# A change to a kernel

A Trainium2 kernel in raw Bass. Each change is traced through the code before it is run; then its result is given, and at the end why.

## The inputs

From the reference program:

~~~python
D_MODEL = 1024
BATCH = 1
SEQ = 256
DEPTH = 2
GRID_W = 64
CTX_LEN = 256
N_EVEN = (DEPTH + 1) // 2
N_ODD = DEPTH // 2
EPS = 1e-6
ROPE_HEAD_DIM = 64
ROPE_FREQS = ROPE_HEAD_DIM // 4
ROPE_BASE = 10000.0
SC_WIDTH = D_MODEL // 2
DA_HEADS = 4
DA_HEAD_DIM = ROPE_HEAD_DIM
DA_V_DIM = 2 * DA_HEAD_DIM
DA_QK_WIDTH = DA_HEADS * 2 * DA_HEAD_DIM
DA_WIDTH = DA_HEADS * DA_V_DIM
Q_BLOCK = 128
EVEN_SPLITS = (SC_WIDTH, 2 * SC_WIDTH, 3 * SC_WIDTH, 3 * SC_WIDTH + DA_QK_WIDTH, 3 * SC_WIDTH + 2 * DA_QK_WIDTH)
EVEN_IN = 3 * SC_WIDTH + 2 * DA_QK_WIDTH + DA_WIDTH
EVEN_OUT = SC_WIDTH + DA_WIDTH
POOL_WINDOWS = (2, 4, 8, 16)
POOL_RADII = tuple(w // 2 for w in POOL_WINDOWS)
POOL_GROUPS = 4
POOL_WIDTH = D_MODEL // 2
POOL_GROUP_DIM = POOL_WIDTH // POOL_GROUPS
RET_HEADS = 4
RET_QK_DIM = ROPE_HEAD_DIM
RET_V_DIM = 2 * RET_QK_DIM
RET_QK_WIDTH = RET_HEADS * RET_QK_DIM
RET_WIDTH = RET_HEADS * RET_V_DIM
RET_CHUNK = 128
ODD_OUT = POOL_WIDTH + RET_WIDTH
CHUNK = 64
def setup_inputs(seed=0):
    out = dict(first_inputs(seed))
    for name, value in second_inputs(seed + 1).items():
        if name != "x":
            out[name + "_2"] = value
    return out
def setup_inputs(seed=0):
    import zlib
    import numpy as np
    out = dict(_drawn_inputs(seed))
    spreads = {}
    factors = {'da_q_norm': 8.0,
     'da_k_norm': 8.0,
     'da_lq1': 8.0,
     'da_lk1': 8.0,
     'da_lq2': 8.0,
     'da_lk2': 8.0,
     'da_subln_g': 5.304,
     'pool_scale': 5.709,
     'ret_gn_g': 8.0,
     'ffn_conv_b': 8.0,
     'gdn_norm_w_2': 8.0,
     'hgrn_lb_logits_2': 8.0,
     'hgrn_norm_w_2': 8.0,
     'gla_w_gk2_2': 3.185,
     'gla_b_gk_2': 8.0,
     'gla_norm_w_2': 22.282}
    for name, (base, spread) in spreads.items():
        noise = np.random.default_rng([zlib.crc32(name.encode()), seed]).standard_normal(out[name].shape)
        drawn = base * np.exp(spread * noise) if base else spread * noise
        out[name] = __import__('jax').numpy.asarray(drawn.astype(out[name].dtype))
    for name, factor in factors.items():
        out[name] = (out[name] * factor).astype(out[name].dtype)
    return out
~~~

## The kernel

This version passes the check below. Parts that the changes do not touch are left out, as marked.

~~~python
import math
from contextlib import ExitStack, contextmanager
import numpy as np
import concourse.bass as bass
from concourse import mybir
from concourse.alu_op_type import AluOpType as ALU
F32 = mybir.dt.float32
F32R = mybir.dt.float32r
U32 = mybir.dt.uint32
ACT = mybir.ActivationFunctionType
AX_X = mybir.AxisListType.X
P = 128
D = 1024
KC = D // P
T = 256
TC = T // P
# ... lines 17 to 22 left out
SLOTS = 4
AHEAD = SLOTS - 1
# ... lines 25 to 31 stand in the diff
    at, n = {}, 0
    for name, width in (
# ... lines 34 to 36 left out
        ("gla_norm", 2), ("mix_g", 32), ("mix_b", 32), ("ffn_g", 32), ("ffn_b", 32),
    ):
# ... lines 39 to 44 stand in the diff
    def _of(self, who):
        return self.tally.setdefault(who, [0, 0, None, 0])
# ... lines 47 to 49 left out
    def inc(self, by=1):
        self._of("sent")[1] += by
        return self.sem, by
    def sent(self):
        return self.sem, self._value("sent") + self.ahead
    def due(self, who, n=1):
        self._of(who)[1] += n
        return self.sem, self._value(who) + self.ahead
    def free(self, who, n=1):
        self._of(who)[1] += n
        return self.sem, self._value(who)
    def seen(self, who, back=0):
        return self.sem, self._value(who) + self.ahead - back
@contextmanager
def repeat(eng, trips, *counts):
    with eng.Fori(0, trips) as i:
        for s, who, per in counts:
            t = s._of(who)
            t[0], t[1], t[2], t[3] = t[0] + t[1], 0, i, per
        yield i
    for s, who, per in counts:
        t = s._of(who)
        assert t[1] == per, (who, t, per)
        t[0], t[1], t[2] = t[0] + per * trips, 0, None
def build(nc, a, out, stop=None):
    with ExitStack() as ctx:
        def sb(name, shape, dt=F32):
# ... lines 77 to 80 left out
        def signal(name, ahead=0):
            s = Signal(ctx.enter_context(nc.semaphore(name)), ahead)
            signals.append(s)
            return s
        raw = sb("raw", [P, SLOTS, KC, P])
        w_hi = sb("w_hi", [P, SLOTS, KC, P], F32R)
        w_lo = sb("w_lo", [P, SLOTS, KC, P], F32R)
        X = sb("X", [P, KC, 2 * T])
        M = sb("M", [P, KC, T])
        R = sb("R", [P, 8, 512])
        W = sb("W", [P, 8, 512])
        VC, NV = vector_columns()
        vec = sb("vec", [P, NV])
        ident, ones, halves, swap = (sb(n, [P, P]) for n in ("ident", "ones", "halves", "swap"))
        rope_cos, rope_sin = sb("rope_cos", [P, T]), sb("rope_sin", [P, T])
        tri = sb("tri", [P, 2 * P])
        level_mask = sb("level_mask", [P, 2, LEVELS, P], U32)
        w_ba = sb("w_ba", [P, 2, KC, 16])
        w_gk = sb("w_gk", [P, KC, 16])
        w_gk2 = sb("w_gk2", [17, 512])
        pool_w = sb("pool_w", [P, 4, P])
        modv = sb("modv", [P, 2, 48, 2])
        modA = sb("modA", [P, 2, 2, KC, 2])
        silu_c = sb("silu_c", [P, KC, 2])
        small = sb("small", [P, 160])
        eps = sb("eps", [P, 2])
        credit = sb("credit", [P, 16])
        with nc.sbuf_tensor("Pj", [P, 24, 2 * T], F32) as Pj:
# ... lines 109 to 112 left out
        Xs = sb("Xs", [P, 2 * KC, 2 * T], F32R)
        hid = Fs[:, 0:22, :].rearrange("p c t -> p (c t)").rearrange("p (a c t) -> p a c t", a=2, t=T)
        work = W[:, 4:8, :].rearrange("p c (a t) -> p (c a) t", a=2)
        Xl = X[:, :, 0:T]
        P2 = Pj[:, :, :].rearrange("p c (a t) -> p (c a) t", a=2)
# ... lines 118 to 130 stand in the diff
        gemm_out = signal("gemm_out")
        gemm_taken = signal("gemm_taken", BANKS)
        dve_step = signal("dve_step")
# ... lines 134 to 136 left out
        mod_turned = signal("mod_turned")
        mod_ready = signal("mod_ready")
# ... lines 139 to 143 left out
        affine = signal("affine")
# ... lines 145 to 151 stand in the diff
        gn_sum = signal("gn_sum")
# ... lines 153 to 176 left out
        inv_done = signal("inv_done")
# ... lines 178 to 184 stand in the diff
        if stop:
            plan = plan[:[p[0] for p in plan].index(stop) + 1]
        runs, kinds = [], []
        for name, n, kind in plan:
# ... lines 189 to 191 left out
                runs[-1] += n
# ... lines 193 to 200 stand in the diff
                src = a[name]
                def load(chunk, part, slot, after):
                    if after is not None:
                        sp.wait_ge(after[0].sem, after[1])
                    blocks = PARTS[part] if down else KC
                    of = src[chunk] if isinstance(chunk, int) else src[bass.ds(chunk, 1)].rearrange("a p n -> p (a n)")
                    sp.dma_start(raw[:, slot, 0:blocks, :].rearrange("p k n -> p (k n)"),
                                 of[:, part * KC * P:(part * KC + blocks) * P]).then_inc(loaded[slot].sem, 16)
                def used(g):
                    if g < 0:
                        return None
                    return (gemm_out, g + 1) if kinds[g] == "raw" else (lo_ready, kinds[:g + 1].count("split"))
                per = 12 if down else SLOTS
# ... lines 214 to 219 stand in the diff
                        by, first = used(g)
                        load(i * 4 + t // 3 if down else i * per + t, t % 3 if down else 0, u % SLOTS, (by, i * per + first))
# ... lines 222 to 238 stand in the diff
            def begin(self):
                self.left, self.at = self.runs.pop(0), 0
# ... lines 241 to 245 left out
            def skip(self, n):
                self.at += n
                self.left -= n
        ahead = {"act": Ahead(), "dve": Ahead()}
# ... lines 250 to 270 left out
        act_counts = ((hi_ready, "sent", BANKS), *((loaded[s], "act", 16) for s in range(SLOTS)), (gemm_out, "act", BANKS),
                      (gemm_taken, "act", BANKS))
        dve_counts = ((lo_ready, "sent", BANKS), (hi_ready, "dve", BANKS), (gemm_out, "dve", BANKS), (gemm_taken, "dve", BANKS))
        def act_tile(act, tiles=1, wait=False):
            for _ in range(tiles):
                split_hi(act, ahead["act"].next())
                here = gemm_out.due("act")
            if wait:
                act.wait_ge(*here)
        def dve_tile(dve, tiles=1):
            for _ in range(tiles):
                split_lo(dve, ahead["dve"].next())
        def dve_pass(dve, tiles):
            with repeat(dve, tiles // SLOTS, *dve_counts):
                dve_tile(dve, SLOTS)
                gemm_out.due("dve", SLOTS)
                gemm_taken.due("dve", SLOTS)
            ahead["dve"].skip(tiles - SLOTS)
# ... lines 289 to 292 left out
        def pe_features(pe, tiles, n, ready=None):
            def tile(u, first):
                pe.wait_ge(*lo_ready.due("pe"))
                pe.wait_ge(*gemm_taken.free("pe"))
                for k in range(KC):
                    if first:
                        ready(k)
                    last = pe_block(gb[:, u % BANKS, 0:n], u % SLOTS, k, Xs[:, k, 0:n], Xs[:, KC + k, 0:n], k == 0, k == KC - 1)
                last.then_inc(*gemm_out.inc())
            peel = SLOTS if ready or tiles == SLOTS else 0
            for u in range(peel):
                tile(u, ready is not None and u == 0)
            if tiles > peel:
                with repeat(pe, (tiles - peel) // SLOTS, (gemm_out, "sent", SLOTS), (gemm_taken, "pe", SLOTS), (lo_ready, "pe", SLOTS)):
                    for u in range(SLOTS):
                        tile(u, False)
        def pe_tokens(pe, tiles, n):
            with repeat(pe, tiles // SLOTS, (gemm_out, "sent", SLOTS), (gemm_taken, "pe", SLOTS), (lo_ready, "pe", SLOTS)):
# ... lines 311 to 368 left out
        def act_squares(act, n, tiles, layer_norm=False):
# ... lines 370 to 393 left out
        def dve_split(dve, src, k, n, sig):
            link(dve, nc.vector.tensor_copy(Xs[:, k, 0:n], src))
            nc.vector.tensor_tensor(Xs[:, KC + k, 0:n], src, Xs[:, k, 0:n], ALU.subtract).then_inc(*sig.inc())
# ... lines 397 to 410 left out
        def pe_h(pe):
            def ready(k):
                pe.wait_ge(*h_ready.due("pe"))
            return ready
        def link(dve, ins):
            ins.then_inc(*dve_step.inc())
            dve.wait_ge(*dve_step.sent())
# ... lines 418 to 420 left out
        def dve_ln(dve, split=True):
# ... lines 422 to 430 left out
            def norm(m):
                nc.vector.tensor_tensor(work[:, m, :], work[:, m, :], W[:, 3, T:2 * T], ALU.mult).then_inc(*normed.inc())
            norm(0)
            norm(1)
            for m in range(KC):
                if m + 2 < KC:
# ... lines 437 to 453 stand in the diff
                gemm_taken.due("dve")
                if layer is None:
                    last = nc.vector.scalar_tensor_tensor(out=X[:, m, 0:T], in0=X[:, m, 0:T], scalar=DN_ALPHA,
                                                          in1=gb[:, m % BANKS, 0:T], op0=ALU.mult, op1=ALU.add)
                else:
                    for s in range(n // T):
                        cols = slice(s * T, (s + 1) * T)
                        last = nc.vector.scalar_tensor_tensor(out=X[:, m, cols], in0=gb[:, m % BANKS, cols],
                                                              scalar=modv[:, layer, part * KC + m, s:s + 1],
                                                              in1=X[:, m, cols], op0=ALU.mult, op1=ALU.add)
                        if s + 1 < n // T:
                            last.then_inc(*dve_step.inc())
                last.then_inc(*gemm_taken.inc())
                if tiles > 0:
                    dve_tile(dve)
        def dve_ffn(dve, layer, n, split=True):
            conv = layer is not None
            def pair(i):
                for u in range(2):
# ... lines 473 to 475 left out
                    if conv:
                        dve.wait_ge(*here)
                        at = lambda c: vec[:, bass.ds(i * 2 + (u + c), 1)] if not isinstance(i, int) else vec[:, j + c:j + c + 1]
# ... lines 479 to 507 left out
        def act_ffn(act, layer, n, split=True):
# ... lines 509 to 525 left out
        def act_keep(act, chunks, to, src, func=ACT.Identity):
            if func == ACT.Silu:
                use_table(SILU)
            with repeat(act, chunks // BANKS, *act_counts, (gemm_taken, "sent", BANKS)) as i:
                for u in range(BANKS):
                    act_tile(act, 1, wait=True)
                    gemm_taken.due("act")
                    nc.scalar.activation(to(i * BANKS + u), src(gb[:, u, :]), func).then_inc(*gemm_taken.inc())
            ahead["act"].skip(chunks - BANKS)
        def act_keep_tokens(act, tiles, n, to):
            per = n // P // 2
            with repeat(act, tiles // BANKS, *act_counts, (gemm_taken, "sent", BANKS)) as i:
# ... lines 538 to 555 left out
        def gn_act(act, items, scale, n, parts=1, ready=None):
# ... lines 557 to 594 left out
        def rope_pe(pe, src, i, wait):
            wait()
            pe.wait_ge(*roped.free("pe"))
            nc.tensor.matmul(free_banks[i % 2][:, 0:T], swap[:, :], src[:, 0:T], start=True, stop=True).then_inc(*turned.inc())
        def rope_dve(dve, src, i):
            dve.wait_ge(*turned.due("dve"))
            dve.wait_ge(*roped.sent())
# ... lines 602 to 648 stand in the diff
        E = Hn
        mixer_items0 = [(Pj[:, h, :], Pj[:, h, :], small[:, 8:9], None) for h in range(HR)]
# ... lines 651 to 691 left out
        def act_even(act):
# ... lines 693 to 701 left out
            def exps(u):
                act.wait_ge(*negmax.due("act"))
                n = 2 * T if UNITS[u][1] < 2 else T
                for m in range(2):
                    c = 16 + 2 * (u % 2) + m
                    last = nc.scalar.activation(E[:, 2 * (u % 2) + m, 0:n], gb[:, 2 * (u % 2) + m, 0:n], ACT.Exp,
                                                bias=small[:, c:c + 1], scale=0.125, accum_out=small[:, c + 4:c + 5])
                last.then_inc(*probs.inc())
            exps(0)
            for u, (h, b) in enumerate(UNITS):
# ... lines 712 to 715 left out
                nc.scalar.activation(E[:, 6 + u % 2, 0:n], mb[:, u % 2, 0:n], ACT.Identity).then_inc(*probs_kept.inc())
                if b == 3:
                    act.wait_ge(*head_out.due("act"))
                    nc.scalar.activation(Pj[:, h, :], free_banks[h % 2], ACT.Identity).then_inc(*head_kept.inc())
            act.wait_ge(*head_kept.sent())
# ... lines 721 to 727 stand in the diff
            link(dve, nc.vector.tensor_scalar(small[:, 8:9], vcol("subln"), 1.0 - LAM_INIT, None, ALU.mult))
            gn_dve(dve, qk_items, 2 * T, extra=lambda i: rope_dve(dve, Pj[:, i], i))
            for c in range(4):
# ... lines 731 to 733 left out
                tap = [vcol("sc_conv", 4 * t + c) for t in range(3)]
# ... lines 735 to 766 left out
        pool_mat = M[:, :, :].rearrange("p (a g) t -> p a g t", a=TC)
        wf, wb = Pj[:, 22:24, :], R[:, 6:8, :]
        ret_att = [Hn[:, 2 * s:2 * s + 2, :].rearrange("p c t -> p (c t)").rearrange("p (k t) -> p k t", t=T) for s in range(2)]
        pooled = Hn[:, 4:6, :].rearrange("p c t -> p (c t)").rearrange("p (g t) -> p g t", t=T)
# ... lines 771 to 776 stand in the diff
                pe.wait_ge(*gemm_taken.free("pe"))
                for k in range(KC):
                    if u == 0:
                        pe.wait_ge(*h_ready.due("pe"))
                    last = pe_block(gb[:, u, 0:n], u, k, Xs[:, k, 0:n], Xs[:, KC + k, 0:n], k == 0, k == KC - 1)
                last.then_inc(*gemm_out.inc())
# ... lines 783 to 820 left out
            def ready(k):
                pe.wait_ge(*(mix_ready.due("pe") if k < 4 else gn_applied.due("pe")))
            pe_out(pe, T, ready, T)
        def act_odd(act):
            alink(act, nc.scalar.activation(small[:, 48:56], vcol("decay", 0, 8), ACT.Exp))
            nc.scalar.activation(lg, small[:, 48:56], ACT.Identity, scale=-1.0).then_inc(*act_step.inc())
            for i in range(4):
                n = T if i < 2 else 2 * T
                act_tile(act, 1, wait=True)
                gemm_taken.due("act")
                nc.scalar.activation(Pj[:, i, 0:n], gb[:, i, 0:n], ACT.Identity).then_inc(*gemm_taken.inc())
# ... lines 832 to 837 stand in the diff
                nc.scalar.activation(wf, fwd, ACT.Exp, scale=lg[:, h:h + 1])
                nc.scalar.activation(wb, bwd, ACT.Exp, scale=lg[:, 4 + h:5 + h]).then_inc(*decay_exp.inc())
            decay_used.due("act")
            use_table(SILU)
            for i in range(4):
                act_tile(act, 1, wait=True)
# ... lines 844 to 852 left out
            for h in range(HR):
                act.wait_ge(*head_out.due("act"))
                nc.scalar.activation(M[:, 4 + h, :], mb[:, h % 2, 0:T], ACT.Identity).then_inc(*head_kept.inc())
            act.wait_ge(*head_kept.sent())
# ... lines 857 to 862 stand in the diff
                for z, mask in ((wf, fwd_mask), (wb, bwd_mask)):
                    nc.vector.tensor_tensor(z[:, 0, :], z[:, 0, :], mask, ALU.mult).then_inc(*dve_step.inc())
                dve.wait_ge(*dve_step.sent())
                nc.vector.tensor_tensor(Pj[:, 14 + 2 * h:16 + 2 * h, :], wf, wb, ALU.add).then_inc(*decay_used.inc())
# ... lines 867 to 902 left out
        e_last, beta_g = small[:, 0:8], small[:, 8:16]
        l2_items = [(P2[:, c, :], P2[:, c, :], P ** -0.5 if c < HG else 1.0, None) for c in range(2 * HG)]
# ... lines 905 to 917 stand in the diff
                last = nc.tensor.matmul(sbank[:, 64 + 8 * t:72 + 8 * t], tri[:, 0:P], g_tok[:, t, :], start=True, stop=True)
            pe.wait_ge(*gemm_taken.seen("pe"))
# ... lines 920 to 994 left out
            for g in range(2):
                pe.wait_ge(*act_a.due("pe"))
                pe.wait_ge(*dve_a.due("pe"))
                for h in quad(g):
                    to = gb[:, g, (h % 4) * P:(h % 4 + 1) * P]
# ... lines 1000 to 1003 left out
            for g in range(4):
# ... lines 1005 to 1007 left out
                for h in (2 * g, 2 * g + 1):
                    to = bank[:, (h % 2) * T:(h % 2 + 1) * T]
# ... lines 1010 to 1016 left out
        def head_items(mixer):
            gain = {"gdn0": vcol("gdn_norm", 0), "gdn1": vcol("gdn_norm", 1), "hgrn": vcol("hgrn_norm")}[mixer]
# ... lines 1019 to 1032 stand in the diff
            act.wait_ge(*dve_a.due("act"))
            alink(act, nc.scalar.activation(ln_t, soft, ACT.Exp, scale=-1.0))
            alink(act, nc.scalar.activation(ln_t, ln_t, ACT.Ln, bias=ones[:, 0:1]))
            nc.scalar.activation(e_small[:, 0, :], vcol("a_log", 8 * i, 8), ACT.Exp)
            nc.scalar.activation(beta, sbank[:, 0:32].rearrange("p (a c) -> p a c", a=2)[:, :, 0:8], ACT.Exp, scale=-1.0).then_inc(*act_a.inc())
# ... lines 1038 to 1056 left out
            for c, to, bank in ((0, v_new[0], gb), (1, state, mb), (2, v_new[1], gb)):
                for g in range(2):
                    act.wait_ge(*pe_a.due("act"))
                    nc.scalar.activation(to[:, 4 * g:4 * g + 4, :], bank[:, g, :].rearrange("p (h t) -> p h t", h=4), ACT.Identity).then_inc(*act_a.inc())
            for g in range(4):
                act.wait_ge(*pe_a.due("act"))
                bank = gb[:, 2 + g, :] if g < 2 else mb[:, g - 2, :]
                nc.scalar.activation(M[:, 2 * g:2 * g + 2, :], bank.rearrange("p (h t) -> p h t", h=2), ACT.Identity).then_inc(*act_step.inc())
            act.wait_ge(*act_step.sent())
# ... lines 1066 to 1076 stand in the diff
                    link(dve, nc.vector.tensor_scalar(t, a, tap[3], None, ALU.mult))
                    for k in (2, 1):
                        link(dve, nc.vector.scalar_tensor_tensor(out=t[:, 3 - k:T], in0=a[:, 0:T - 3 + k], scalar=tap[k], in1=t[:, 3 - k:T],
                                                                 op0=ALU.mult, op1=ALU.add))
                    nc.vector.scalar_tensor_tensor(out=t[:, 3:T], in0=a[:, 0:T - 3], scalar=tap[0], in1=t[:, 3:T],
# ... lines 1082 to 1089 stand in the diff
            link(dve, nc.vector.tensor_tensor(y_small, ba[:, :, 8:16], dt, ALU.add))
            nc.vector.scalar_tensor_tensor(out=soft, in0=y_small, scalar=-1.0, in1=y_small, op0=ALU.mult, op1=ALU.max).then_inc(*dve_a.inc())
# ... lines 1092 to 1396 left out
        def _(act):
            act_mod(act)
# ... lines 1399 to 1412 stand in the diff
                for s in range(SLOTS):
# ... lines 1414 to 1419 stand in the diff
                act_squares(act, T, 1)
# ... lines 1421 to 1426 left out
            for i, mixer in second:
                if f"{mixer}_in" in names:
                    {"hgrn": act_hgrn, "gla": act_gla}.get(mixer, lambda e: act_gdn(e, i // 3))(act)
                    act_squares(act, T, 1, layer_norm=True)
                    act_ln(act, "mix", i)
# ... lines 1432 to 1446 stand in the diff
            dve_begin(dve)
# ... lines 1448 to 1458 stand in the diff
                dve_odd(dve)
# ... lines 1460 to 1476 left out
def shape_tables():
    i = np.arange(P)
    halves = ((i[:, None] // 64) == (i[None, :] // 64)).astype(np.float32)
    swap = np.zeros((P, P), np.float32)
# ... lines 1481 to 1489 left out
    tri = np.concatenate([(i[:, None] <= i[None, :]), np.ones((P, P), bool)], 1).astype(np.float32)
# ... lines 1491 to 1493 left out
    tables = np.zeros((P, 6, 512), np.float32)
# ... lines 1495 to 1514 left out
def lay_out(v):
# ... lines 1516 to 1519 left out
    down = lambda w: f(w.reshape(FC, P, KC, P).transpose(2, 1, 0, 3).reshape(KC, P, FC * P))
# ... lines 1521 to 1536 stand in the diff
    r["gla_in"], r["gla_out"] = tile(w[:, :3072]), tile(v["gla_w_out_2"][0])
# ... lines 1538 to 1548 left out
    vec = {
        "c": np.stack([v["c"][0].reshape(KC, P), v["c_ctx"].reshape(KC, P)], 2).transpose(1, 0, 2).reshape(P, 16),
        "mod_b": col(v["mod_b"]), "norm1_g": col(v["norm1_g"]), "norm2_g": col(v["norm2_g"]), "sc_conv": taps(v["sc_conv_w"][0]),
# ... lines 1552 to 1555 left out
        "gdn_conv": np.concatenate([taps(v["gdn_conv_w_2"][i]) for i in range(2)], 1),
# ... lines 1557 to 1560 left out
    at, n = vector_columns()
# ... lines 1562 to 1576 left out
~~~

## The check

Each version is built for the chip and then run in the instruction-level simulator with its race detector on. The run must end, and the outputs must be finite and agree with the reference within bounds. A version can fail by a data race, a semaphore race, a deadlock, NaN or inf, wrong values, a read of memory that it has not written, or a refusal by the build. The simulator fills memory that was never written with NaN and refuses most reads of bytes that still belong to an earlier tile. The race detector takes semaphore waits and drains, with what follows from them, as order. Queue order serves between TensorE's matmuls and transposes, except in the row-tile case below; on another engine it does not order a compute instruction's write after an earlier compute instruction's read, whatever the distance. It also counts as data races, when nothing orders them, two engines on one PSUM bank and 32-partition quadrant, reads included; two matmuls from different row tiles of one tiling mode into one bank and quadrant; and two Pool instructions in which different Q7 cores both read or both write the same 16 partitions, the cores being counted from each operand's start partition. A wait on an engine's compute instruction covers its earlier compute instructions. Most reads of SBUF or PSUM bytes last written under another tensor's name are refused, padding included.

## Change 1, to the kernel above

~~~diff
--- before.py
+++ after.py
@@ -25,7 +25,8 @@
 PARTS = (8, 8, 6)
 BANKS = 4
 LEVELS = 7
-MOD_TILES = 48
+MOD_TILES = 16
+MOD_LATER = 32 + 48
 HR = 4
 HG = 8
 def vector_columns():
@@ -39,6 +40,8 @@
         at[name] = n
         n += width
     return at, n
+FIRST_CONSTS = ("ident", "halves", "swap", "rope_cos", "rope_sin", "tri")
+LATER_CONSTS = ("pool_w", "w_ba", "level_mask", "w_gk", "w_gk2")
 class Signal:
     def __init__(self, sem, ahead=0):
         self.sem, self.ahead, self.tally = sem, ahead, {}
@@ -118,13 +121,21 @@
         Pflat = Pj[:, :, :].rearrange("p c t -> p (c t)")
         Hflat = Hn[:, :, :].rearrange("p c t -> p (c t)")
         Rflat = R[:, :, :].rearrange("p c t -> p (c t)")
+        mod_ring = [R[:, 2 * u:2 * u + 2, :].rearrange("p c t -> p (c t)") for u in range(4)]
+        c_rows = M[:, :, :].rearrange("p c t -> p (c t)").rearrange("p (s d) -> p s d", s=2)
         gb = psum("gb", [P, BANKS, 512])
         mb = psum("mb", [P, 3, 512])
         sbank = psum("sbank", [P, 512])
         free_banks = [mb[:, 2, :], sbank[:, :]]
-        consts_in = signal("consts_in")
+        vec_in = signal("vec_in")
+        x_in = signal("x_in")
         const_made = signal("const_made")
-        late_consts = signal("late_consts")
+        consts_rest = signal("consts_rest")
+        later_consts = signal("later_consts")
+        c_rows_in = signal("c_rows_in")
+        c_rows_ready = signal("c_rows_ready")
+        mod_loaded = [signal(f"mod_loaded{s}") for s in range(4)]
+        mod_used = signal("mod_used")
         loaded = [signal(f"loaded{s}") for s in range(SLOTS)]
         hi_ready = signal("hi_ready")
         lo_ready = signal("lo_ready")
@@ -145,7 +156,7 @@
         h_ready = signal("h_ready")
         conv_done = signal("conv_done")
         silu_done = signal("silu_done")
-        conv_kept = signal("conv_kept", BANKS)
+        conv_kept = signal("conv_kept", 3)
         kept = signal("kept")
         gn_src = signal("gn_src")
         gn_sq = signal("gn_sq")
@@ -178,7 +189,7 @@
         block = ctx.enter_context(nc.Block())
         def vcol(name, i=0, n=1):
             return vec[:, VC[name] + i:VC[name] + i + n]
-        plan = [("mod0", MOD_TILES, "raw"), ("mod1", MOD_TILES, "raw"), ("ev_in", 24, "split"), ("ev_out", 8, "split"), ("up0", 44, "split"),
+        plan = [("mod", MOD_TILES, "raw"), ("ev_in", 24, "split"), ("ev_out", 8, "split"), ("up0", 44, "split"),
                 ("down0", 24, "raw"), ("od_in", 16, "split"), ("od_out", 8, "split"), ("up1", 44, "split"), ("down1", 24, "split")]
         for i, (mixer, n) in enumerate((("gdn0", 32), ("hgrn", 32), ("gla", 24), ("gdn1", 32))):
             plan += [(f"{mixer}_in", n, "split"), (f"{mixer}_out", 8, "split"), (f"up_2_{i}", 44, "split"), (f"down_2_{i}", 24, "split")]
@@ -193,8 +204,7 @@
             kinds += [kind] * n
         @block.sync
         def _(sp):
-            sp.dma_start(vec[:, :], a["vec"]).then_inc(*consts_in.inc(16))
-            sp.dma_start(X[:, :, :], a["x"]).then_inc(*consts_in.inc(16))
+            sp.dma_start(vec[:, :], a["vec"]).then_inc(*vec_in.inc(16))
             start = 0
             for name, n, kind in plan:
                 down = name.startswith("down")
@@ -214,6 +224,8 @@
                 peel = 0 if start >= SLOTS and kinds[start - 1] == kinds[start] else per
                 for t in range(peel):
                     load(t // 3 if down else t, t % 3 if down else 0, t % SLOTS, used(start + t - SLOTS))
+                if start == 0:
+                    sp.dma_start(X[:, :, :], a["x"]).then_inc(*x_in.inc(16))
                 with sp.Fori(0, (n - peel) // per) as i:
                     for u in range(per):
                         g, t = start + peel + u - SLOTS, peel + u
@@ -222,17 +234,29 @@
                 start += n
         @block.gpsimd
         def _(pool):
-            for n in ("ident", "halves", "swap", "rope_cos", "rope_sin", "tri", "level_mask", "w_ba", "w_gk", "w_gk2",
-                      "pool_w", "tables", "pool_mat"):
-                to = {"ident": ident, "halves": halves, "swap": swap, "rope_cos": rope_cos, "rope_sin": rope_sin,
-                      "tri": tri, "level_mask": level_mask, "w_ba": w_ba, "w_gk": w_gk, "w_gk2": w_gk2, "pool_w": pool_w}
-                to = R[:, 0:6, :] if n == "tables" else M[:, :, :] if n == "pool_mat" else to[n][:]
-                pool.dma_start(to, a[n]).then_inc(*late_consts.inc(16))
+            to = {"ident": ident, "halves": halves, "swap": swap, "rope_cos": rope_cos, "rope_sin": rope_sin, "tri": tri,
+                  "level_mask": level_mask, "w_ba": w_ba, "w_gk": w_gk, "w_gk2": w_gk2, "pool_w": pool_w}
+            for n in FIRST_CONSTS:
+                pool.dma_start(to[n][:], a[n]).then_inc(*consts_rest.inc(16))
+            pool.dma_start(M[:, :, :], a["c_rows"]).then_inc(*c_rows_in.inc(16))
             nc.gpsimd.memset(ones[:, :], 1.0).then_inc(*const_made.inc())
             nc.gpsimd.memset(eps[:, 0:1], EPS).then_inc(*const_made.inc())
             nc.gpsimd.memset(eps[:, 1:2], LN_EPS).then_inc(*const_made.inc())
             for i, s in enumerate(s for s in signals if s.ahead):
                 nc.gpsimd.memset(credit[:, i:i + 1], 0.0).then_inc(s.sem, s.ahead)
+            def load(t, u):
+                pool.dma_start(mod_ring[u], a["mod_later"][bass.ds(t, 1)].rearrange("a p n -> p (a n)")).then_inc(mod_loaded[u].sem, 16)
+            for u in range(4):
+                load(u, u)
+            with repeat(pool, (MOD_LATER - 4) // 4, (mod_used, "pool", 4)) as i:
+                for u in range(4):
+                    pool.wait_ge(*mod_used.due("pool"))
+                    load(i * 4 + (u + 4), u)
+            pool.wait_ge(*mod_used.due("pool", 4))
+            pool.dma_start(R[:, 0:6, :], a["tables"]).then_inc(*later_consts.inc(16))
+            pool.dma_start(M[:, :, :], a["pool_mat"]).then_inc(*later_consts.inc(16))
+            for n in LATER_CONSTS:
+                pool.dma_start(to[n][:], a[n]).then_inc(*later_consts.inc(16))
         class Ahead:
             def __init__(self):
                 self.runs, self.left, self.at = list(runs), 0, 0
@@ -437,17 +461,21 @@
                     norm(m + 2)
                 dve.wait_ge(*affine.due("dve"))
                 if split:
-                    dve_split(dve, X[:, m, 0:T], m, T, h_ready)
-        def act_ln(act, which, i):
+                    nc.vector.tensor_tensor(Xs[:, KC + m, 0:T], X[:, m, 0:T], Xs[:, m, 0:T], ALU.subtract).then_inc(*h_ready.inc())
+        def act_ln(act, which, i, split=True):
             act.wait_ge(*moments.due("act"))
             alink(act, nc.scalar.activation(W[:, 3, 0:T], W[:, 3, 0:T], ACT.Ln, bias=eps[:, 1:2]))
             nc.scalar.activation(W[:, 3, T:2 * T], W[:, 3, 0:T], ACT.Exp, scale=-0.5).then_inc(*rstd_ready.inc())
             for m in range(KC):
                 act.wait_ge(*normed.due("act"))
-                nc.scalar.activation(X[:, m, 0:T], work[:, m, :], ACT.Identity, bias=vcol(f"{which}_b", KC * i + m),
-                                     scale=vcol(f"{which}_g", KC * i + m)).then_inc(*affine.inc())
-        def dve_residual(dve, layer, part, n, tiles):
+                gain = dict(bias=vcol(f"{which}_b", KC * i + m), scale=vcol(f"{which}_g", KC * i + m))
+                if split:
+                    nc.scalar.activation(Xs[:, m, 0:T], work[:, m, :], ACT.Identity, **gain)
+                nc.scalar.activation(X[:, m, 0:T], work[:, m, :], ACT.Identity, **gain).then_inc(*affine.inc())
+        def dve_residual(dve, layer, part, n, tiles, beside=None):
             for m in range(KC):
+                if beside:
+                    beside(m)
                 if tiles > 1:
                     dve_tile(dve, tiles - 1)
                 dve.wait_ge(*gemm_out.due("dve", abs(tiles)))
@@ -602,47 +630,65 @@
             nc.vector.tensor_tensor(W[:, 2, 0:T], src[:, 0:T], rope_cos[:, :], ALU.mult).then_inc(*dve_step.inc())
             link(dve, nc.vector.tensor_tensor(W[:, 2, T:2 * T], free_banks[i % 2][:, 0:T], rope_sin[:, :], ALU.mult))
             nc.vector.tensor_tensor(src[:, 0:T], W[:, 2, 0:T], W[:, 2, T:2 * T], ALU.add).then_inc(*roped.inc())
-        mod_row = [Pflat[0:2, s * 6144:(s + 1) * 6144] for s in range(2)]
+        mod_row = Pflat[0:2, 0:MOD_TILES * P]
         def pe_mod(pe):
             pe.wait_ge(*silu_c_ready.due("pe"))
-            for layer in range(2):
-                with repeat(pe, MOD_TILES // SLOTS, (gemm_out, "sent", SLOTS), (gemm_taken, "pe", SLOTS),
-                            *((loaded[s], "pe", 16) for s in range(SLOTS))):
-                    for u in range(SLOTS):
-                        pe.wait_ge(*loaded[u].due("pe", 16))
-                        pe.wait_ge(*gemm_taken.free("pe"))
-                        for k in range(KC):
-                            last = nc.tensor.matmul(gb[0:2, u, 0:P], silu_c[:, k, :], raw[:, u, k, :], start=k == 0, stop=k == KC - 1)
-                        last.then_inc(*gemm_out.inc())
-                pe.wait_ge(*late_consts.due("pe", 16 * 13) if layer == 0 else late_consts.seen("pe"))
-                pe.wait_ge(*gemm_taken.seen("pe"))
-                for j in range(48):
-                    last = nc.tensor.transpose(mb[:, layer, 2 * j:2 * j + 2], mod_row[layer][:, j * P:(j + 1) * P], ident[0:2, 0:2])
-                last.then_inc(*mod_turned.inc())
+            with repeat(pe, MOD_TILES // SLOTS, (gemm_out, "sent", SLOTS), (gemm_taken, "pe", SLOTS),
+                        *((loaded[s], "pe", 16) for s in range(SLOTS))):
+                for u in range(SLOTS):
+                    pe.wait_ge(*loaded[u].due("pe", 16))
+                    pe.wait_ge(*gemm_taken.free("pe"))
+                    for k in range(KC):
+                        last = nc.tensor.matmul(gb[0:2, u, 0:P], silu_c[:, k, :], raw[:, u, k, :], start=k == 0, stop=k == KC - 1)
+                    last.then_inc(*gemm_out.inc())
+            pe.wait_ge(*consts_rest.due("pe", 16 * len(FIRST_CONSTS)))
+            pe.wait_ge(*gemm_taken.seen("pe"))
+            for j in range(MOD_TILES):
+                last = nc.tensor.transpose(mb[:, 0, 2 * j:2 * j + 2], mod_row[:, j * P:(j + 1) * P], ident[0:2, 0:2])
+            last.then_inc(*mod_turned.inc())
         def act_mod(act):
             use_table(SILU)
-            act.wait_ge(*consts_in.due("act", 32))
+            act.wait_ge(*vec_in.due("act", 16))
             nc.scalar.activation(silu_c[:, :, :].rearrange("p k s -> p (k s)"), vcol("c", 0, 16), ACT.Silu).then_inc(*silu_c_ready.inc())
             for s in range(SLOTS):
-                loaded[s].due("act", 16 * 2 * MOD_TILES // SLOTS)
-            for layer in range(2):
-                with repeat(act, MOD_TILES // BANKS, (gemm_out, "act", BANKS), (gemm_taken, "act", BANKS), (gemm_taken, "sent", BANKS)) as i:
-                    for u in range(BANKS):
-                        act.wait_ge(*gemm_out.due("act"))
-                        gemm_taken.due("act")
-                        row = mod_row[layer].rearrange("p (j n) -> p j n", n=P)
-                        nc.scalar.activation(row[:, bass.ds(i * BANKS + u, 1), :], gb[0:2, u, 0:P], ACT.Identity).then_inc(*gemm_taken.inc())
+                loaded[s].due("act", 16 * MOD_TILES // SLOTS)
+            row = mod_row.rearrange("p (j n) -> p j n", n=P)
+            with repeat(act, MOD_TILES // BANKS, (gemm_out, "act", BANKS), (gemm_taken, "act", BANKS), (gemm_taken, "sent", BANKS)) as i:
+                for u in range(BANKS):
+                    act.wait_ge(*gemm_out.due("act"))
+                    gemm_taken.due("act")
+                    nc.scalar.activation(row[:, bass.ds(i * BANKS + u, 1), :], gb[0:2, u, 0:P], ACT.Identity).then_inc(*gemm_taken.inc())
+            act.wait_ge(*c_rows_in.due("act", 16))
+            nc.scalar.activation(M[:, :, :], M[:, :, :], ACT.Silu).then_inc(*c_rows_ready.inc())
+        def mod_scale(layer, norm):
+            g = vcol(f"norm{norm + 1}_g", KC * layer, KC).unsqueeze(2).broadcast_to([P, KC, 2])
+            scale = modv[:, layer, 8 * (3 * norm + 1):8 * (3 * norm + 2), :]
+            return nc.vector.scalar_tensor_tensor(out=modA[:, layer, norm], in0=scale, scalar=1.0, in1=g, op0=ALU.add, op1=ALU.mult)
         def dve_mod(dve):
-            gemm_out.due("dve", 2 * MOD_TILES)
-            gemm_taken.due("dve", 2 * MOD_TILES)
-            for layer in range(2):
-                dve.wait_ge(*mod_turned.due("dve"))
-                b = vcol("mod_b", 48 * layer, 48).unsqueeze(2).broadcast_to([P, 48, 2])
-                link(dve, nc.vector.tensor_tensor(modv[:, layer], mb[:, layer, 0:96].rearrange("p (j s) -> p j s", s=2), b, ALU.add))
-                for norm in range(2):
-                    g = vcol(f"norm{norm + 1}_g", KC * layer, KC).unsqueeze(2).broadcast_to([P, KC, 2])
-                    scale = modv[:, layer, 8 * (3 * norm + 1):8 * (3 * norm + 2), :]
-                    last = nc.vector.scalar_tensor_tensor(out=modA[:, layer, norm], in0=scale, scalar=1.0, in1=g, op0=ALU.add, op1=ALU.mult)
+            gemm_out.due("dve", MOD_TILES)
+            gemm_taken.due("dve", MOD_TILES)
+            dve.wait_ge(*mod_turned.due("dve"))
+            to = modv[:, 0, 0:MOD_TILES]
+            b = vcol("mod_b", 0, MOD_TILES).unsqueeze(2).broadcast_to([P, MOD_TILES, 2])
+            link(dve, nc.vector.tensor_tensor(to, mb[:, 0, 0:2 * MOD_TILES].rearrange("p (j s) -> p j s", s=2), b, ALU.add))
+            mod_scale(0, 0).then_inc(*mod_ready.inc())
+        def dve_mod_tile(dve, layer, chunk, u):
+            dve.wait_ge(*mod_loaded[u].due("dve", 16))
+            at = slice(chunk, chunk + 1) if isinstance(chunk, int) else bass.ds(chunk, 1)
+            sums = small[:, 80 + 2 * u:82 + 2 * u]
+            product = W[:, 2:4, :].rearrange("p c t -> p (c t)")
+            for s in range(2):
+                last = nc.vector.tensor_tensor_reduce(mod_ring[u] if s else product, mod_ring[u], c_rows[:, s, :], 1.0, 0.0, ALU.mult, ALU.add,
+                                                      sums[:, s:s + 1])
+                link(dve, last)
+            b = vec[:, VC["mod_b"] + 48 * layer:VC["mod_b"] + 48 * layer + 48]
+            nc.vector.tensor_tensor(modv[:, layer, at, :], sums.unsqueeze(1), b[:, at].unsqueeze(2).broadcast_to([P, 1, 2]),
+                                    ALU.add).then_inc(*mod_used.inc())
+        def dve_mod_done(dve, layer, norms):
+            dve.wait_ge(*mod_used.sent())
+            for norm in norms:
+                last = mod_scale(layer, norm)
+            if norms:
                 last.then_inc(*mod_ready.inc())
         qk_items = [(Pj[:, c, :], Pj[:, c, :], vcol("q_norm" if c < 4 else "k_norm"), None) for c in range(8)]
         UNITS = [(h, b) for h in range(HR) for b in range(4)]
@@ -721,7 +767,16 @@
             gn_act(act, mixer_items0, 1.0 / P, 2 * T)
             mixed.due("act", len(UNITS))
         def dve_even(dve):
-            dve_pass(dve, 24)
+            dve.wait_ge(*c_rows_ready.due("dve"))
+            with repeat(dve, 6, *dve_counts, *((mod_loaded[u], "dve", 16) for u in range(4)), (mod_used, "sent", 4),
+                        (dve_step, "sent", 8)) as i:
+                for u in range(4):
+                    dve_tile(dve)
+                    gemm_out.due("dve")
+                    gemm_taken.due("dve")
+                    dve_mod_tile(dve, 0, i * 4 + (u + MOD_TILES), u)
+            ahead["dve"].skip(20)
+            dve_mod_done(dve, 0, (1,))
             dve.wait_ge(*lam_exp.due("dve"))
             link(dve, nc.vector.tensor_tensor(small[:, 4:5], small[:, 3:4], small[:, 2:3], ALU.subtract))
             link(dve, nc.vector.tensor_scalar(small[:, 4:5], small[:, 4:5], -LAM_INIT, None, ALU.add))
@@ -771,6 +826,7 @@
         ret_items = [(M[:, 4 + h, :], M[:, 4 + h, :], vcol("ret_gn"), Pj[:, 10 + h, 0:T]) for h in range(HR)]
         lg = small[:, 40:48]
         def pe_odd(pe):
+            pe.wait_ge(*later_consts.due("pe", 16 * (2 + len(LATER_CONSTS))))
             for u in range(4):
                 n = T if u < 2 else 2 * T
                 pe.wait_ge(*lo_ready.due("pe"))
@@ -832,6 +888,7 @@
             act_keep_tokens(act, 4, 2 * T, lambda i: Pj[:, 4:8, bass.ds(i * T, T)])
             act_keep_tokens(act, 4, T, lambda i: Pj[:, 8:10, bass.ds(i * T, T)])
             act.wait_ge(*act_step.sent())
+            act.wait_ge(*later_consts.due("act", 16 * (2 + len(LATER_CONSTS))))
             for h in range(HR):
                 if h:
                     act.wait_ge(*decay_used.due("act"))
@@ -857,6 +914,7 @@
             gn_act(act, ret_items, 1.0 / P, T)
             mixed.due("act", HR)
         def dve_odd(dve):
+            dve.wait_ge(*later_consts.due("dve", 16 * (2 + len(LATER_CONSTS))))
             dve_pass(dve, 12)
             for h in range(HR):
                 dve.wait_ge(*decay_exp.due("dve"))
@@ -905,13 +963,13 @@
         bcast = lambda z, shape: z.broadcast_to(shape)
         tri_all = tri[:, 0:P].unsqueeze(1).broadcast_to([P, 2 * HG, P])
         def pe_gdn(pe, i, ready):
-            pe_features(pe, 24, T, ready)
+            pe_features(pe, 4, T, ready)
             for t in range(TC):
                 for k in range(KC):
                     last = nc.tensor.matmul(sbank[:, 16 * t:16 * t + 16], X[:, k, t * P:(t + 1) * P], w_ba[:, i, k, :],
                                             start=k == 0, stop=k == KC - 1)
             last.then_inc(*pe_a.inc())
-            pe_features(pe, 8, T)
+            pe_features(pe, 28, T)
             gn_pe(pe, l2_items, ones, T)
             pe.wait_ge(*dve_a.due("pe", 2))
             for t in range(TC):
@@ -1019,14 +1077,16 @@
             return [(M[:, h, :], M[:, h, :], gain, P2[:, 24 + h, :]) for h in range(HG)]
         def act_gdn(act, i):
             use_table(SILU)
-            with repeat(act, 6, *act_counts, (conv_kept, "sent", BANKS), (conv_done, "act", BANKS)) as r:
-                for u in range(BANKS):
+            with repeat(act, HG, *act_counts, (conv_kept, "sent", 3), (conv_done, "act", 3), (gemm_taken, "sent", 1)) as r:
+                for u in range(3):
                     act_tile(act)
                     gemm_taken.due("act")
                     act.wait_ge(*conv_done.due("act"))
-                    nc.scalar.activation(P2[:, bass.ds(r * BANKS + u, 1), :], W[:, 4 + u, 0:T], ACT.Silu).then_inc(*conv_kept.inc())
-            ahead["act"].skip(20)
-            act_keep(act, 8, lambda c: P2[:, bass.ds(c + 24, 1), :], lambda z: z[:, 0:T], ACT.Silu)
+                    nc.scalar.activation(P2[:, bass.ds(r * 3 + u, 1), :], W[:, 4 + u, 0:T], ACT.Silu).then_inc(*conv_kept.inc())
+                act_tile(act, 1, wait=True)
+                gemm_taken.due("act")
+                nc.scalar.activation(P2[:, bass.ds(r + 3 * HG, 1), :], gb[:, 3, 0:T], ACT.Silu).then_inc(*gemm_taken.inc())
+            ahead["act"].skip(28)
             alink(act, nc.scalar.activation(small[:, 158:159], eps[:, 0:1], ACT.Identity))
             use_table(LN_EXP)
             act.wait_ge(*pe_a.due("act"))
@@ -1066,11 +1126,11 @@
             gn_act(act, head_items(f"gdn{i}"), 1.0 / P, T)
             dve_a.due("act", 13)
         def dve_gdn(dve, i):
-            with repeat(dve, 6, *dve_counts, (conv_done, "sent", BANKS), (gemm_taken, "sent", BANKS), (conv_kept, "dve", BANKS),
-                        (dve_step, "sent", 3 * BANKS)) as r:
-                for u in range(BANKS):
+            with repeat(dve, HG, *dve_counts, (conv_done, "sent", 3), (gemm_taken, "sent", 3), (conv_kept, "dve", 3),
+                        (dve_step, "sent", 9)) as r:
+                for u in range(3):
                     a, t = gb[:, u, 0:T], W[:, 4 + u, 0:T]
-                    tap = [vec[:, bass.ds(r * BANKS + (u + VC["gdn_conv"] + 96 * i + 24 * k), 1)] for k in range(4)]
+                    tap = [vec[:, bass.ds(r * 3 + (u + VC["gdn_conv"] + 96 * i + 24 * k), 1)] for k in range(4)]
                     dve.wait_ge(*gemm_out.due("dve"))
                     gemm_taken.due("dve")
                     dve.wait_ge(*conv_kept.free("dve"))
@@ -1082,8 +1142,10 @@
                                                    op0=ALU.mult, op1=ALU.add).then_inc(*gemm_taken.inc())
                     nc.vector.memset(small[:, 150 + u:151 + u], 0.0).then_inc(*conv_done.inc())
                     dve_tile(dve)
-            ahead["dve"].skip(20)
-            dve_pass(dve, 8)
+                dve_tile(dve)
+                gemm_out.due("dve")
+                gemm_taken.due("dve")
+            ahead["dve"].skip(28)
             dve.wait_ge(*pe_a.due("dve"))
             ba = sbank[:, 0:32].rearrange("p (a c) -> p a c", a=2)
             dt = vcol("dt_bias", 8 * i, 8).unsqueeze(1).broadcast_to([P, 2, 8])
@@ -1399,14 +1461,16 @@
             act.wait_ge(*const_made.due("act", 3))
             act_begin(act)
             use_table(LN_EXP)
+            act.wait_ge(*x_in.due("act", 16))
             for m in range(KC):
                 act.wait_ge(*sum_done.free("act"))
                 nc.scalar.activation(W[:, m % 2, :], X[:, m, :], ACT.Square).then_inc(*sq_ready.inc())
-            act.wait_ge(*mod_ready.due("act", 2))
+            act.wait_ge(*mod_ready.due("act"))
             act_rms(act, 0, 0, 2 * T)
             if "ev_in" in names:
                 act_even(act)
                 act_squares(act, 2 * T, 1)
+                act.wait_ge(*mod_ready.due("act"))
                 act_rms(act, 0, 1, 2 * T)
             if "up0" in names:
                 act_ffn(act, 0, 2 * T, split=False)
@@ -1414,6 +1478,7 @@
                     loaded[s].due("act", 16 * 24 // SLOTS)
                 act_squares(act, 2 * T, -3)
                 act_begin(act)
+                act.wait_ge(*mod_ready.due("act"))
                 act_rms(act, 1, 0, 2 * T)
             if "od_in" in names:
                 act_odd(act)
@@ -1432,15 +1497,16 @@
                 if f"up_2_{i}" in names:
                     act_ffn(act, None, T)
                     act_squares(act, T, 3, layer_norm=True)
-                    act_ln(act, "ffn", i)
+                    act_ln(act, "ffn", i, i < 3)
             if stop is None:
                 act.wait_ge(*affine.sent())
                 act.dma_start(out, Xl).then_inc(*stored.inc(16))
                 act.wait_ge(*stored.sent())
         @block.vector
         def _(dve):
-            dve.wait_ge(*consts_in.due("dve", 32))
-            dve.wait_ge(*late_consts.due("dve", 16 * 13))
+            dve.wait_ge(*vec_in.due("dve", 16))
+            dve.wait_ge(*x_in.due("dve", 16))
+            dve.wait_ge(*consts_rest.due("dve", 16 * len(FIRST_CONSTS)))
             nc.vector.tensor_tensor(small[0:64, 0:2], vec[0:64, VC["lam"]:VC["lam"] + 4:2], vec[0:64, VC["lam"] + 1:VC["lam"] + 4:2],
                                     ALU.mult).then_inc(*lam_prod.inc())
             dve_mod(dve)
@@ -1448,11 +1514,16 @@
             dve_rms(dve, 2 * T)
             if "ev_in" in names:
                 dve_even(dve)
-                dve_residual(dve, 0, 2, 2 * T, 1)
+                dve_residual(dve, 0, 2, 2 * T, 1, lambda m: dve_mod_tile(dve, 0, 40 + m, m % 4))
+                dve_mod_done(dve, 0, ())
                 dve_rms(dve, 2 * T)
             if "up0" in names:
                 dve_ffn(dve, 0, 2 * T, split=False)
-                dve_residual(dve, 0, 5, 2 * T, -3)
+                def beside(m):
+                    for t in range(6 * m, 6 * m + 6):
+                        dve_mod_tile(dve, 1, t, t % 4)
+                dve_residual(dve, 0, 5, 2 * T, -3, beside)
+                dve_mod_done(dve, 1, (0, 1))
                 dve_begin(dve)
                 dve_rms(dve, 2 * T)
             if "od_in" in names:
@@ -1521,16 +1592,20 @@
     col = lambda z: z.reshape(-1, P).T
     r = {"x": f(np.concatenate([v["x"][0].T.reshape(KC, P, T), v["ctx"][0].T.reshape(KC, P, T)], 2).transpose(1, 0, 2))}
     for i in range(2):
-        r[f"mod{i}"] = tile(v["mod_w"][i])
         r[f"up{i}"], r[f"down{i}"] = up(v["ffn_w_up"][i]), down(v["ffn_w_down"][i])
+    r["mod"] = tile(v["mod_w"][0][:, :MOD_TILES * P])
+    rest = np.concatenate([v["mod_w"][0][:, MOD_TILES * P:], v["mod_w"][1]], 1)
+    r["mod_later"] = f(rest.T.reshape(MOD_LATER, P, D))
+    r["c_rows"] = f(np.broadcast_to(np.stack([v["c"][0], v["c_ctx"]]).reshape(1, KC, T), (P, KC, T)))
     w = v["ev_w_in"][0]
     r["ev_in"] = tile(np.concatenate([w[:, 1536:3072], w[:, 512:1536], w[:, 0:512]], 1))
     w = v["od_w_in"][0]
     r["od_in"] = tile(np.concatenate([w[:, 512:1536], w[:, 0:512], w[:, 1536:2048]], 1))
     r["ev_out"], r["od_out"] = tile(v["ev_w_out"][0]), tile(v["od_w_out"][0])
     for i in range(2):
-        w = v["gdn_w_in_2"][i]
-        r[f"gdn{i}_in"], r[f"gdn{i}_out"] = tile(w[:, :4096]), tile(v["gdn_w_out_2"][i])
+        w = tile(v["gdn_w_in_2"][i][:, :4096])
+        w = np.concatenate([w[:24].reshape(HG, 3, P, D), w[24:].reshape(HG, 1, P, D)], 1).reshape(32, P, D)
+        r[f"gdn{i}_in"], r[f"gdn{i}_out"] = f(w), tile(v["gdn_w_out_2"][i])
     w = v["hgrn_w_in_2"][0]
     r["hgrn_in"], r["hgrn_out"] = tile(np.concatenate([w[:, 1024:2048], w[:, 0:1024], w[:, 2048:]], 1)), tile(v["hgrn_w_out_2"][0])
     w = v["gla_w_in_2"][0]
~~~

### Trace

1. The diff, in order:
   - Constants: `MOD_TILES` 48→16, `MOD_LATER`=80, const lists split.
   - Views: `mod_ring` (four 1024-float pieces of R), `c_rows` (M as 2×1024). New semaphores; `conv_kept` credit 4→3.
   - Plan/SP: one `mod` run of 16; x loads after the first four weight tiles.
   - Pool: first consts, `c_rows`, an 80-tile ring, then tables, `pool_mat` and later consts.
   - LN: ACT writes Xs high parts, DVE only subtracts.
   - `dve_residual` gains `beside`.
   - `pe_mod`, `act_mod`, `dve_mod` cut to 16 tiles; `dve_mod_tile` added (W[:,2:4], small 80:88, modv).
   - Even, odd: mod tiles in the loop; waits on `later_consts`.
   - GDN: tiles regrouped 3 conv + 1 gate; beta matmuls after 4 tiles.
   - Main blocks: `x_in` and three `mod_ready` waits. Host layouts.

2. SP. `mod` is first, so `peel`=4, with `used` None for negative g. Then x is sent, so no wait precedes it. ACT waits `x_in` 16 before the squares and DVE waits `x_in` 16. The `ev_in` peel waits on `gemm_out` 13..16. ACT accounts 16·16/4=64 per `loaded`. No cycle appears.

3. First mod part. PE loops 4 trips of 4, `consts_rest` waits 16·6=96, and transposes fill mb bank 0 columns 0:32. `mod_row` is 2048 wide, equal to 16·128. DVE reads mb and links, then `mod_scale(0,0)` uses modv 8:16, which is written. Shift 0:8 is written too. `mod_ready`=1 meets ACT's first wait.

4. Ring counts. Pool loads t=0..3 and then 19 trips, i*4+u+4, the last being 18·4+7=79. Waits on `mod_used` run 1..76, then `due(4)` gives 80. DVE: 6·4=24 tiles (layer 0 chunks 16..39), 8 in the residual (40..47), 48 for layer 1, total 80. Slots: t=24 begins at u=0 and `m % 4` agrees; t=32 begins at u=0 and `t % 4` agrees. Each slot's semaphore has one DMA in flight, since load t+4 follows `mod_used` of tile t, which follows DVE's wait on load t. The Trainium skill's DMA page asks for one semaphore per in-flight slot; here that holds.

5. Can a mod tile race with its predecessor on DVE? `sums` of slot u is rewritten four tiles later, after `mod_loaded[u]`, which rests on `mod_used` of the prior reader. `product` is rewritten after `link` waits. The s=1 pass writes `mod_ring[u]` in place, elementwise, and the reload waits for `mod_used`. The add reads linked sums. Two links by four tiles equal the declared `(dve_step, "sent", 8)`. All tensor operands are in SBUF, 1024 elements each.

6. R and M ownership. The old kernel put tables in R[:,0:6] and pool_mat in M at the start and held them to the odd mixer, so nothing before it overwrote those. R[:,6:8], the last slot, has its printed user, `wb`, in the odd mixer. Pool overwrites M only after `mod_used` 80, so `c_rows` reads are finished. ACT's Silu over M waits `c_rows_in`, and DVE waits `c_rows_ready`. PE, ACT and DVE wait `later_consts` 16·7=112, the full total of seven DMAs, before the odd mixer; `wb` writes by ACT follow that too.

7. W[:,2:4] as `product`: does an earlier reader of that scratch remain? The rms body and FFN tail are left out. The rope's printed reads of W[:,2] finish before a later rope's `roped.sent()` wait, and the attention and head phases lie before the residual. The squares seen write W[:, m % 2]. For the residual after the FFN, `beside(0)` precedes the `gemm_out` wait, so the order there rests on unprinted FFN lines. This stays open without evidence of failure.

8. mod consumers. Residual part 2 reads modv 16:24 and rms (0,1) needs 24:40; `dve_mod_done` waits `mod_used.sent()` at 24 first and increments `mod_ready` to 2. Part 5 reads 40:48, after the second done with 32. Layer 1 done gives `mod_ready` 3. ACT waits 1, 2, 3. Later chunk writes do not touch rows being read.

9. LN. ACT writes Xs[:,m], then X with `affine`. DVE waits `affine`, which covers the earlier ACT instruction, then subtracts. PE's previous reads of Xs precede the `gemm_out` that the residual awaited, and ACT follows through `moments`. `h_ready` thus covers both halves for PE. In the final block `i < 3` skips the Xs writes for i=3 only; the DVE call is left out.

10. GDN loop. Host rows become 3 conv tiles and 1 gate tile per r; r=0 stores P2 0..2 and 24, r=3 stores 9..11 and 27, r=7 stores 21..23 and 31. Taps follow r*3+u. `conv_kept` credit 3 matches three W slots: wait n needs n−3 kept. Declared counts 3, 3, 9 and 1 match. Four tiles are traced, and skip 28 totals 32. PE: 4 peeled with `ready`, beta, then 7 trips of 4; all `h_ready` waits precede the beta matmuls, so X is complete.

11. `gemm_taken` is now raised by DVE and ACT in one loop. Can DVE's take of tile 4r+4 stand in for ACT's take of 4r+3? Those two are not ordered with each other. Below them the order is fixed: ACT reaches 4r+3 only after `conv_done` of 4r+2. The wait at risk is PE's for tile 4r+7, bank 3, value 4r+8, credit 4. Before it PE waits `lo_ready` of 4r+7. With `AHEAD`=3, ACT's split of 4r+7 is issued in the handling of 4r+4, behind the bank-3 activation, and DVE's split of it follows DVE's take of 4r+4. So both increments have landed when PE reaches that wait, and the bank is free. Waits for 4r+4..4r+6 need exact prefixes: 4r+1, 4r+2, 4r+3 takes. The ambiguity cannot release PE early, for r=0, r=3 or r=6.

12. PSUM banks in that loop: DVE reads banks 0..2, ACT bank 3, PE writes a bank after its take. ACT waits `gemm_out` through `act_tile(..., wait=True)`. sbank's beta write now occurs earlier, but its prior statistics readers precede `h_ready`.

13. Weighing: counts agree, and no certain fault was found. Riskiest is bank 3 under the shared `gemm_taken`, closed by `pe.wait_ge(*lo_ready.due("pe"))` standing ahead of the `gemm_taken` wait. Residual doubt lies in how the detector treats the two unordered increments and in unprinted W users. The forecast is a pass.

Verdict before the run: it passes the check (chance of passing: 72 in 100).

### Result

The version passed the check.

## Why change 1 passed

A near version failed with a data race:

~~~text
PsumBankConflict: PSUM bank conflict (core 0): PE WRITE(mb) and the earlier DVE WRITE(mb) both use PSUM bank 4, partitions 0-31, and nothing orders them: the earlier instruction is DVE instruction #147 and engine PE is only synchronized with DVE instructions through #131.
Prior Instruction I-16118 : DVE TENSOR_TENSOR_REDUCE out=[dt.float32@mb_set:[[1536, 128], [1, 1024]], dt.float32@modv_set:R[DVE_tmp_16116][[192, 128], [2, 1]]] in=[dt.float32@R_set+3072:[[4096, 128], [1, 1024]], dt.float32@M_set:[[2048, 128], [1, 1024]], 0, 1] isa_opcode=174 verify=True op_name=TENSOR_TENSOR_REDUCE rd1_en=True subdim=0 shape=CustomDveShape.TTSS imm2=0.0 row=1 perf_max=0 stateful=False 
[cut]
~~~

From that version to this one (the hunks that bear on the fault; 15 others are left out):

~~~diff
--- before.py
+++ after.py
@@ -677,15 +676,15 @@
             dve.wait_ge(*mod_loaded[u].due("dve", 16))
             at = slice(chunk, chunk + 1) if isinstance(chunk, int) else bass.ds(chunk, 1)
-            product = mb[:, 0:2, :].rearrange("p c t -> p (c t)")
+            sums = small[:, 80 + 2 * u:82 + 2 * u]
+            product = W[:, 2:4, :].rearrange("p c t -> p (c t)")
             for s in range(2):
                 last = nc.vector.tensor_tensor_reduce(mod_ring[u] if s else product, mod_ring[u], c_rows[:, s, :], 1.0, 0.0, ALU.mult, ALU.add,
-                                                      modv[:, layer, at, s])
-                if s == 0:
-                    link(dve, last)
-            last.then_inc(*mod_used.inc())
-        def dve_mod_done(dve, layer, first, n, norms):
+                                                      sums[:, s:s + 1])
+                link(dve, last)
+            b = vec[:, VC["mod_b"] + 48 * layer:VC["mod_b"] + 48 * layer + 48]
+            nc.vector.tensor_tensor(modv[:, layer, at, :], sums.unsqueeze(1), b[:, at].unsqueeze(2).broadcast_to([P, 1, 2]),
+                                    ALU.add).then_inc(*mod_used.inc())
+        def dve_mod_done(dve, layer, norms):
             dve.wait_ge(*mod_used.sent())
-            to, b = mod_bias(layer, first, n)
-            link(dve, nc.vector.tensor_tensor(to, to, b, ALU.add))
             for norm in norms:
                 last = mod_scale(layer, norm)
@@ -771,5 +770,5 @@
             dve.wait_ge(*c_rows_ready.due("dve"))
             with repeat(dve, 6, *dve_counts, *((mod_loaded[u], "dve", 16) for u in range(4)), (mod_used, "sent", 4),
-                        (dve_step, "sent", 4)) as i:
+                        (dve_step, "sent", 8)) as i:
                 for u in range(4):
                     dve_tile(dve)
~~~

The easiest place to break was the scratch for the throwaway products in `dve_mod_tile`. The passing version has `product = W[:, 2:4, :].rearrange("p c t -> p (c t)")`, which is SBUF. The near version had `mb[:, 0:2, :]`, 1024 fp32 per partition, which covers PSUM banks 4 and 5 because `gb` takes the first four.

Its message names a DVE `TENSOR_TENSOR_REDUCE` with `out=[dt.float32@mb_set:[[1536, 128], [1, 1024]]`, reading `R_set+3072`. That is slot u=3 of `mod_ring` in the s=0 pass, the only pass that writes `product`. A later PE write to bank 4, partitions 0-31 followed, with PE synchronized with DVE only through #131 while the write was #147. `mod_used` is waited on by Pool and DVE in the printed lines, not by PE, and PE's other waits covered DVE only through #131, so nothing told PE that the scratch written by #147 was free. Which PE write it was is not named; likely the next use of `mb` after the even input projection.

The deciding rule is in the check's description and the message: two engines on one PSUM bank and quadrant need an order. The Trainium skill's PSUM page agrees, by bank and quadrant. With `product` in W, PE cannot touch it as a writer, since it writes PSUM only. The accumulators in `small` and the `link` after both passes keep the DVE's own chain ordered.

On a chip. No chip run of this version is shown, and a pass in the simulator leaves that open.

The trace in hindsight. The forecast was right. Step 5 came closest to deciding it: it put the product in SBUF and checked the links, two by four equal to 8, but did not draw the point that a PSUM scratch would need an order with PE. The riskiest access it named, bank 3 under the shared `gemm_taken`, is sound by step 11 and is not what the near version broke.

False words in step 5: "1024 elements each"; the closing add works on 2 elements per partition, `sums` being two columns wide. Step 6 is also wrong that ACT waits for `later_consts` before the odd mixer: only `pe_odd` and `dve_odd` begin with that wait, while in `act_odd` it stands after the first activations and the `act_keep_tokens` calls, still ahead of the `wf` and `wb` activations.

Step 7 left the earlier users of W[:,2:4] open on left-out lines; the pass settles that for the simulator. Step 11 rests on the left-out body of `Ahead`, step 12 on unprinted users of `sbank`, and step 6 infers R and M ownership.

To carry over. When a change adds a discarded output to an instruction of an engine other than PE, check whose memory it lands in: in a PSUM bank and quadrant that PE later writes, it needs a wait that PE itself makes, even though nobody reads the value.
